# Transformer layer with rotary attention, gated convolution, feed-forward block and two norms

A Trainium2 kernel in Tile, and a series of changes to it. Each change is traced through the code, then its result is given.

The kernel streams packed weights from `wpack` in chunks of up to 2048 columns into `raws`, and splits each unit into a high part `h`, mostly on ScalarE, and a low part `l`, mostly on VectorE, so that three TensorE products (`mm3`) stand for one precise product. `slot` functions place these splits a look-ahead set per slot in front of the products and interleave them with the stages of attention, convolution, gating and the feed-forward block. Large buffers share tags of the one-slot pool `big`, the split weights use 11 slots each of `wh` and `wl`, and the raw chunks after the early ones use four slots. Reads and writes of each tile are ordered by the semaphores that the framework derives from the written order, and a tile takes its slot at its first write. The last four `down` rows have their row mean removed through `negmean`, so that the mean for the final normalization of the second token half is known before their products.

## The inputs

The reference program's inputs, by name, type and shape:

~~~text
x: float32 [1, 256, 1024]
positions: int32 [1, 256]
w_in: float32 [1, 1024, 5120]
b_gate: float32 [1, 2048]
w_attn_out: float32 [1, 512, 1024]
conv_w_mix: float32 [1, 3, 512]
w_conv_out: float32 [1, 512, 1024]
w_o: float32 [1, 1024, 1024]
ln1_g: float32 [1, 1024]
ln1_b: float32 [1, 1024]
w_up: float32 [1, 1024, 5632]
conv_w_ffn: float32 [1, 3, 5632]
w_down: float32 [1, 2816, 1024]
ln2_g: float32 [1, 1024]
ln2_b: float32 [1, 1024]
~~~

## The kernel

This version passes the check below. Parts that the changes do not touch are left out, as marked.

~~~python
import math
from contextlib import ExitStack
import concourse.bass as bass
import concourse.tile as tile
from concourse import mybir
from concourse._compat import with_exitstack
F32 = mybir.dt.float32
F32R = mybir.dt.float32r
BF16 = mybir.dt.bfloat16
I32 = mybir.dt.int32
U16 = mybir.dt.uint16
AF = mybir.ActivationFunctionType
ALU = mybir.AluOpType
P = 128
S = 256
D = 1024
KT = D // P
H = 8
HD = 64
AW = 512
CW = 512
DFF = 2816
NP = DFF // P
ALPHA = 2.0 ** 0.25
EPS = 1e-5
SCALE = 1.0 / math.sqrt(HD)
NEG = -1e30
INV_FREQ = [1.0, 0.1939227432012558, 0.03760603070259094, 0.007292664609849453,
            0.0014142135623842478, 0.00027424818836152554, 5.318295734468848e-05,
            1.0313385246263351e-05]
TWO_PI = 6.283185307179586
PI_LO = 3.1415925
MAGIC = 12582912.0
def two_pi_parts(n, bits):
    parts, rest = [], TWO_PI
    for _ in range(n):
        e = math.floor(math.log2(rest))
        q = 2.0 ** (e - bits + 1)
        c = math.floor(rest / q) * q
        parts.append(c)
        rest -= c
    parts.append(rest)
    return parts
CHUNK = 2048
PIECES = {0: (0, 256, 512, 768, 1280, 1792), 1: (0, 768, 1792), **{c: (0, 1024, 2048) for c in range(36, 40)}}
OFF_B, OFF_C, OFF_H, OFF_G = 3 * AW, 3 * AW + CW, 3 * AW + 2 * CW, 3 * AW + 3 * CW
TAIL = 8
LAST = 4
DOWNS = {3: 2, 4: 1, 5: 2, 6: 2, 7: 1, 8: 2, 9: 2, 10: 2}
def ffn_order():
    out, d = [], 0
    for c in range(NP // 2):
        out.extend(("up", c, v) for v in range(4))
        for _ in range(DOWNS.get(c, 0)):
            out.append(("dn", d, 0))
            d += 1
    out.extend(("dn", i, 0) for i in range(d, NP))
    assert d == NP - TAIL
    return out
def plan():
    chunks, units, first = [], [], {}
    def chunk(*us):
        c, off = len(chunks), 0
        chunks.append([])
        for k, n, blocks in us:
            chunks[c].append(len(units))
            units.append((c, off, k, n, blocks))
            off += k * n
        assert off <= CHUNK
    def mark(name):
        first[name] = len(units)
    def rows(w, k):
        chunk(*[(1, D, [(w, k + u, k + u + 1, 0, D)]) for u in range(2)])
# ... lines 74 to 120 left out
def layer_kernel(ctx: ExitStack, tc: tile.TileContext, x, wpack, cpack, b_gate, ln1_g, ln1_b, ln2_g, ln2_b, out):
    nc = tc.nc
    cst = ctx.enter_context(tc.tile_pool(name="cst", bufs=1))
    big = ctx.enter_context(tc.tile_pool(name="big", bufs=1))
    wp = ctx.enter_context(tc.tile_pool(name="wp", bufs=1))
    tmp = ctx.enter_context(tc.tile_pool(name="tmp", bufs=1))
    psum = ctx.enter_context(tc.tile_pool(name="psum", bufs=4, space=bass.MemoryType.PSUM))
    single = ExitStack()
    ps_pool = single.enter_context(tc.tile_pool(name="qk", bufs=2, space=bass.MemoryType.PSUM))
    ctx.enter_context(tc.manual_schedule())
    def acc_bank(name):
        return psum.tile([P, 512], F32, tag="acc", name=name)
    def ps_bank(name):
        return ps_pool.tile([P, 512], F32, tag="ps", name=name)
    def scratch(shape, name, bufs=None, tag="scr"):
        return tmp.tile(shape, F32, tag=tag, name=name, bufs=bufs or 5)
    halves = None
    xr = None
    RAW_BUFS, HL_BUFS = 4, 11
    RAW_HOMES = {4: "d8", 5: "e8", 6: "rows", 7: "x"}
    EARLY = RAW_BUFS + len(RAW_HOMES)
# ... lines 142 to 146 left out
    def issue_dma(c):
        c = min([c] + hold)
        while len(raws) <= c and len(raws) < len(chunks):
            i = len(raws)
            if i in RAW_HOMES:
                t = big.tile([P, CHUNK], F32, tag=RAW_HOMES[i], name=f"raw{i}")
            else:
                t = wp.tile([P, CHUNK], F32, tag="raw", name=f"raw{i}", bufs=RAW_BUFS)
            raws.append(t)
            for j, (a, b, off) in enumerate(blocks[i]):
                queue = nc.scalar if i == 0 and j % 2 else nc.sync
                queue.dma_start(t[:, a:b], wpack[off:off + P * (b - a)].rearrange("(p n) -> p n", p=P))
    def issue_ready():
        while len(raws) < len(chunks) and all(units[u]["l"] is not None for u in chunks[len(raws) - RAW_BUFS]):
            n = len(raws)
            issue_dma(n)
            if len(raws) == n:
                return
    def load_xr():
        nonlocal xr
        xr = big.tile([P, 2, D], F32, tag="x", name="xr")
        nc.sync.dma_start(xr, x[0].rearrange("(t p) d -> p t d", p=P))
    LAST_UNITS = [U["dn", i] for i in range(NP - LAST, NP)]
    negmean = cst.tile([P, LAST], F32, name="negmean")
    def alloc(u, part, tag):
        k, n = units[u]["shape"]
        units[u][part] = wp.tile([P, k, n], F32R, tag=tag, name=f"{tag}{u}", bufs=HL_BUFS)
    def split_start(u):
        issue_dma(units[u]["chunk"] + RAW_BUFS - 1)
        alloc(u, "h", "wh")
        alloc(u, "l", "wl")
        return units[u]["h"], units[u]["l"]
    def split_h(u):
        issue_dma(units[u]["chunk"] + RAW_BUFS - 1)
        alloc(u, "h", "wh")
        if u in LAST_UNITS:
            j = LAST_UNITS.index(u)
            nc.scalar.activation(units[u]["h"], raw_of(u), AF.Identity, bias=negmean[:, j:j + 1])
        else:
            nc.scalar.activation(units[u]["h"], raw_of(u), AF.Copy)
        if u + MEAN_AHEAD in LAST_UNITS:
            row_mean(u + MEAN_AHEAD)
    MEAN_AHEAD = 3
    def row_mean(u):
        j = LAST_UNITS.index(u)
        raw = raw_of(u)[:, 0]
        nc.scalar.activation(raw, raw, AF.Copy, accum_out=negmean[:, j:j + 1])
        nc.gpsimd.tensor_scalar(negmean[:, j:j + 1], negmean[:, j:j + 1], -1.0 / D, None, op0=ALU.mult)
    def split_l(u):
        alloc(u, "l", "wl")
        if u in LAST_UNITS:
            j = LAST_UNITS.index(u)
            nc.vector.scalar_tensor_tensor(units[u]["l"], raw_of(u), negmean[:, j:j + 1], units[u]["h"].bitcast(F32),
                                           op0=ALU.add, op1=ALU.subtract)
        else:
            nc.vector.tensor_tensor(units[u]["l"], raw_of(u), units[u]["h"].bitcast(F32), op=ALU.subtract)
    def raw_of(u):
        un = units[u]
        k, n = un["shape"]
        return raws[un["chunk"]][:, un["off"]:un["off"] + k * n].rearrange("p (k n) -> p k n", k=k)
    def split_part(u, k0, k1, eng=None):
        un = units[u]
        hl_split(un["h"][:, k0:k1], un["l"][:, k0:k1], raw_of(u)[:, k0:k1], eng)
    def split(u, eng=None):
        if u < len(units) and units[u]["h"] is None:
            split_start(u)
            split_part(u, 0, units[u]["shape"][0], eng)
        elif u < len(units) and units[u]["l"] is None:
            split_l(u)
    def low(l, src, h):
        nc.vector.tensor_tensor(l, src, h.bitcast(F32), op=ALU.subtract)
    def hl_split(h, l, src, eng=None):
        nc.scalar.activation(h, src, AF.Copy)
        (eng or nc.vector).tensor_tensor(l, src, h.bitcast(F32), op=ALU.subtract)
    issue_dma(1)
    warm = acc_bank("warm")
    def warm_up(n):
        some = nc.const_aps.tensor(1.0, (P, P), BF16)
        for i in range(n):
            nc.tensor.matmul(warm[:, 0:P], some, some, start=True, stop=True)
    warm_up(28)
    mask = scratch([P, 512], "mask", tag="fc", bufs=2)
    for c in range(3):
        nc.gpsimd.memset(mask[:, c * P:(c + 1) * P], 0.0)
    nc.gpsimd.affine_select(out=mask[:, 256:384], in_=mask[:, 256:384], compare_op=ALU.is_ge, fill=NEG, base=0,
                            pattern=[[-1, P]], channel_multiplier=1)
    nc.gpsimd.affine_select(out=mask[:, 0:128], in_=mask[:, 0:128], compare_op=ALU.is_ge, fill=NEG, base=0,
                            pattern=[[-1, P]], channel_multiplier=1)
    MASK = [mask[:, 0:128], mask[:, 128:384]]
    PCOL = [slice(0, 128), slice(128, 384)]
    neghalf = cst.tile([P, 1], F32, name="neghalf")
    nc.gpsimd.memset(neghalf, -0.5)
    neghalf2 = cst.tile([P, 1], F32, name="neghalf2")
    invf = cst.tile([P, 8], F32, name="invf")
    for i, f in enumerate(INV_FREQ):
        nc.gpsimd.memset(invf[:, i:i + 1], f)
    consts = cst.tile([P, 146 + 2 * KT], F32, name="consts")
    nc.sync.dma_start(consts, cpack)
    posi = consts[:, 144:146].bitcast(I32)
    LN1G, LN1B = (consts[:, 146 + i * KT:146 + (i + 1) * KT] for i in range(2))
    xT = big.tile([P, KT, 2, S], F32R, tag="xT", name="xT")
    xh, xl = xT[:, :, 0], xT[:, :, 1]
    def w_ffn(tap, j):
        return consts[:, tap * 44 + j:tap * 44 + j + 1]
    def w_mix(tap, j):
        return consts[:, 132 + tap * 4 + j:133 + tap * 4 + j]
    cs = cst.tile([P, 2, 2, 8], F32, name="cs")
    RT = {}
    def rope_tables(part):
# ... lines 256 to 259 left out
        if part == 1:
            n, r = RT["n"], RT["r"]
            for c in parts[1:]:
                nc.vector.scalar_tensor_tensor(r, n, -c, r, op0=ALU.mult, op1=ALU.add)
            nc.vector.tensor_scalar(r[:, 0], r[:, 0], math.pi / 2, None, op0=ALU.add)
            nc.vector.tensor_scalar(r, r, PI_LO, -PI_LO, op0=ALU.min, op1=ALU.max)
# ... lines 266 to 270 left out
        nc.vector.tensor_tensor(ang, posf[:, :, None].to_broadcast([P, 2, 8]),
                                invf[:, None, :].to_broadcast([P, 2, 8]), op=ALU.mult)
        n = RT["n"] = temps[:, 18:50].rearrange("p (f t i) -> p f t i", f=2, t=2)
        r = RT["r"] = temps[:, 50:82].rearrange("p (f t i) -> p f t i", f=2, t=2)
        for f, ph in ((0, 0.25), (1, 0.0)):
            nc.vector.tensor_scalar(n[:, f], ang, 1.0 / TWO_PI, ph, op0=ALU.mult, op1=ALU.add)
        nc.vector.tensor_scalar(n, n, MAGIC, MAGIC, op0=ALU.add, op1=ALU.subtract)
        for f in range(2):
            nc.vector.scalar_tensor_tensor(r[:, f], n[:, f], -parts[0], ang, op0=ALU.mult, op1=ALU.add)
    def mm3(o, ah, al, bh, bl, start, stop):
        nc.tensor.matmul(o, ah, bh, start=start, stop=False)
        nc.tensor.matmul(o, ah, bl, start=False, stop=False)
        nc.tensor.matmul(o, al, bh, start=False, stop=stop)
    def unit_rows(u, k0, banks, ah, al, first, last, ts=(0, 1)):
        un = units[u]
        nk = un["shape"][0]
        for t in ts:
            for k in range(nk):
                mm3(banks[t], ah[:, k0 + k, t * P:(t + 1) * P], al[:, k0 + k, t * P:(t + 1) * P],
                    un["h"][:, k, :], un["l"][:, k, :], first and k == 0, last and k == nk - 1)
    LA = 4
    MIXW = (0, 0, 0, 0)
    MIXS = (10, 10, 8, 11)
    YH = (5, 6, 7, 8, 8, 9, 10, 10, 11, 11, 12, 13, 13, 14, 14, 15, 16, 17, 17, 18, 18, 18, 18, 18)
    YL = (4, 5, 6, 7, 8, 8, 9, 10, 10, 11, 11, 11, 12, 13, 13, 14, 14, 16, 17, 17, 18, 18, 18, 18)
    QK = [ps_pool.tile([P, 2, AW], F32, tag="qk", name=f"qk{t}") for t in range(2)]
    qkH = qkHT = None
    qkT = big.tile([P, 2, 2, KT, P], F32R, tag="b16", name="qkT")
    vpt = big.tile([P, 3584], F32R, tag="c16", name="vpt")
    vp = vpt[:, 0:2048].rearrange("p (t g n) -> p t g n", t=2, g=4)
    PT = vpt[:, 2048:3584].rearrange("p (a j n) -> p a j n", a=2, j=2)
    aT = yT = None
    def qk_plain(t, m):
        nonlocal qkH
        if qkH is None:
            qkH = big.tile([P, 2, 2, 2 * AW], U16, tag="rows", name="qkH")
# ... lines 307 to 321 left out
    def qk_transpose(t):
        nonlocal qkHT
        if qkHT is None:
            qkHT = big.tile([P, 2, 16, P], U16, tag="x", name="qkHT")
        nc.sync.dma_start_transpose(qkHT[:, t], qkH[:, t].rearrange("p w n -> p (w n)"))
    QW = {}
# ... lines 328 to 335 left out
    def qk_part(a, e, t):
        return qkT[:, a, t].rearrange("p (m g) q -> p m (g q)", m=2)[:, :, e * 256:(e + 1) * 256]
    def qk_h(e, t):
        nc.scalar.activation(qk_part(0, e, t), QW[e, t], AF.Copy)
    def qk_l(e, t):
        low(qk_part(1, e, t), QW[e, t], qk_part(0, e, t))
    SB, SM, PR = {}, {}, {}
# ... lines 343 to 355 left out
    def masked(p):
        st = tmp.tile([P, 16], F32, tag="st", name=f"st{p}", bufs=4)
        if p == 2:
            SM["late"] = big.tile([P, 2, 2, 384], F32, tag="rows", name="sm23")
# ... lines 360 to 386 left out
    def words(p):
        return PR[p][0].rearrange("p j n -> p (j n)").bitcast(U16).rearrange("p (n h) -> p h n", h=2)
    def probs_halves(p):
        nonlocal halves
        if p == 0:
            halves = big.tile([P, 2, 1536], U16, tag="x", name="halves")
        nc.vector.tensor_copy(halves[:, 0].rearrange("p (h n) -> p h n", h=2), words(p))
    def probs_T(p):
        nc.sync.dma_start_transpose(halves[:, 1].rearrange("p (m q) -> p m q", q=P), halves[:, 0])
    def probs_words(p):
        src = halves[:, 1].rearrange("p (h n) -> p h n", h=2)
        if STEPS["wE"][p]:
            nc.vector.tensor_copy(words(p), src)
        else:
            nc.scalar.activation(words(p).rearrange("p h n -> p n h"), src.rearrange("p h n -> p n h"), AF.Copy)
    def probs_h(p):
        nc.scalar.activation(PT[:, 0], PR[p][0], AF.Copy)
    def probs_l(p):
        low(PT[:, 1], PR[p][0], PT[:, 0])
    def attend(p):
# ... lines 407 to 411 left out
    def attend_out(p):
        PR[p, "c"] = [scratch([P, 2, S], f"ac{p}_{j}") for j in range(2)]
        for j in range(2):
            nc.scalar.activation(PR[p, "c"][j][0:HD], PR[p, "o"][j][HD:P], AF.Copy)
    def attend_sum(p):
        c, o = PR[p, "c"], PR[p, "o"]
        for j in range(2):
            nc.vector.tensor_tensor(c[0][j * HD:(j + 1) * HD], o[j][0:HD], c[j][0:HD], op=ALU.add)
        nc.vector.tensor_tensor(c[0][:, 0], c[0][:, 0], c[0][:, 1], op=ALU.add)
    def attend_h(p):
        nonlocal aT
        if aT is None:
            aT = big.tile([P, 4, 2, S], F32R, tag="d8", name="aT")
        nc.scalar.activation(aT[:, p, 0, :], PR[p, "c"][0][:, 0], AF.Copy)
    def attend_l(p):
        low(aT[:, p, 1, :], PR[p, "c"][0][:, 0], aT[:, p, 0, :])
    beside = {}
    def at(u, part, f, *a):
        beside.setdefault(u, {}).setdefault(part, []).append((f, a))
    def at_once(u, part, f, *a):
        beside.setdefault(u, {}).setdefault(part, []).insert(0, (f, a))
    done = {"h": 0, "l": 0}
    SPLIT_LAST = U[("up", 0)] + 2
    def slot(u, products=None):
        if products:
            products()
        mine = beside.pop(u, {})
        for f, a in mine.get("pe", []) + mine.get("act", []):
            f(*a)
        ahead = AHEAD[u - C0] if 0 <= u - C0 < len(AHEAD) else (LA + 1, LA)
        while done["h"] <= min(u + ahead[0], SPLIT_LAST):
            if units[done["h"]]["h"] is None:
                split_h(done["h"])
            done["h"] += 1
        for f, a in mine.get("act2", []) + mine.get("first", []):
            f(*a)
        while done["l"] <= min(u + ahead[1], SPLIT_LAST):
            if units[done["l"]]["l"] is None:
                split_l(done["l"])
            done["l"] += 1
        for f, a in mine.get("dve", []):
            f(*a)
    def v_parts(t):
        o = vp[:, t].rearrange("p g (a d) -> p g a d", d=HD)
        return o[:, :, 0:4:2], o[:, :, 1:4:2], banks[2][t].rearrange("p (g j d) -> p g j d", g=4, j=2)
    def evac_v():
        for t in range(2):
            h, _, b = v_parts(t)
            nc.scalar.activation(h, b, AF.Copy)
    def v_low(t):
        h, l, b = v_parts(t)
        low(l, b, h)
    def open_ps():
        nonlocal ps_pool
        single.close()
        ps_pool = single.enter_context(tc.tile_pool(name="ps", bufs=4, space=bass.MemoryType.PSUM))
    C0 = U[OFF_H]
    EARLY_SPLITS = C0 + 6
    STEPS = dict(vl=[3, 0],
             qw=[5, 7, 9, 13],
             qwE=[1, 1, 1, 0],
             qh=[7, 9, 11, 14],
             ql=[6, 9, 12, 16],
             s=[5, 11],
             m=[13, 17, 23, 24],
             e=[15, 21, 24, 31],
             n=[17, 23, 33, 37],
             w=[23, 25, 37, 43],
             wE=[0, 1, 0, 0],
             h=[24, 30, 38, 44],
             l=[25, 36, 39, 45],
             av=[13, 19, 22, 24],
             out=[26, 38, 44, 49],
             sum=[35, 42, 48, 51],
             ah=[41, 47, 50, 54],
             al=[44, 52, 53, 55],
             c1=[21, 35],
             c2a=[23, 26, 38, 41],
             c2d=[25, 29, 41, 44],
             c3=[35, 49],
# ... lines 492 to 504 left out
    AHEAD = list(zip(STEPS["lah"], STEPS["lal"]))
    def on(engine, step, f, *a):
        u, part = divmod(step, 2)
        at(C0 + u, (("act", "act2"), ("first", "dve"))[engine][part], f, *a)
    for t in range(2):
        at(C0, "first", rope, t)
        at(C0, "first", qk_transpose, t)
    for t in range(2):
        on(1, STEPS["vl"][t], v_low, t)
    at(C0 + 2, "first", open_ps)
    for i in range(4):
        on(STEPS["qwE"][i], STEPS["qw"][i], qk_words, i // 2, i % 2)
        on(0, STEPS["qh"][i], qk_h, i // 2, i % 2)
        on(1, STEPS["ql"][i], qk_l, i // 2, i % 2)
    for g in range(2):
        at(C0 + STEPS["s"][g], "pe", scores, (2 * g, 2 * g + 1))
    for p in range(4):
        on(1, STEPS["m"][p], masked, p)
        on(0, STEPS["e"][p], exps, p)
        on(1, STEPS["n"][p], normalize, p)
        on(1, STEPS["n"][p], probs_halves, p)
        on(1, STEPS["n"][p], probs_T, p)
        on(STEPS["wE"][p], STEPS["w"][p], probs_words, p)
        on(0, STEPS["h"][p], probs_h, p)
        on(1, STEPS["l"][p], probs_l, p)
        at(C0 + STEPS["av"][p], "pe", attend, p)
        on(0, STEPS["out"][p], attend_out, p)
        on(1, STEPS["sum"][p], attend_sum, p)
        on(0, STEPS["ah"][p], attend_h, p)
        on(1, STEPS["al"][p], attend_l, p)
    def x_split(k):
        issue_dma(max(k + RAW_BUFS - 1, min(k, RAW_BUFS) + EARLY - 1))
        if k == 1:
            nc.vector.tensor_copy(xh[:, k, :], raws[k][:, 0:S])
            low(xl[:, k, :], raws[k][:, 0:S], xh[:, k, :])
        else:
            hl_split(xh[:, k, :], xl[:, k, :], raws[k][:, 0:S])
    def qkv_split(k):
        if k < KT:
# ... lines 544 to 551 left out
    def qkv_weights(k, m):
        ua, ub = (units[U["qkv"] + 3 * k + 1 + e] for e in range(2))
        return (ub["h"][:, 0, :], ub["l"][:, 0, :]) if m == 2 else (ua["h"][:, m, :], ua["l"][:, m, :])
    banks = [[QK[t][:, m] for t in range(2)] for m in range(2)] + [[acc_bank(f"v{t}") for t in range(2)]]
    def qkv_passes(k, m, ts, ps):
        wh, wl = qkv_weights(k, m)
        for t in ts:
            for p in ps:
                nc.tensor.matmul(banks[m][t], (xl if p == 2 else xh)[:, k, t * P:(t + 1) * P], wl if p == 1 else wh,
                                 start=k == 0 and p == 0, stop=k == KT - 1 and p == 2)
    def low_last(k, m):
        for p in (0, 2, 1):
            qkv_passes(k, m, (0, 1), (p,))
    w0, wh0, wl0 = (a[:, 0] for a in (raw_of(1), *split_start(1)))
    def first_q(c, ps):
        cc = slice(c * 256, c * 256 + 256)
        for p in ps:
            for t in range(2):
                nc.tensor.matmul(banks[0][t][:, cc], (xl if p == 2 else xh)[:, 0, t * P:(t + 1) * P],
                                 (wl0 if p == 1 else wh0)[:, cc], start=c == 0 and p == 0, stop=False)
    issue_dma(EARLY - 1)
    nc.scalar.activation(xh[:, 0, :], raws[0][:, 0:S], AF.Copy)
    nc.vector.tensor_copy(wh0[:, 0:256], w0[:, 0:256])
    nc.vector.tensor_tensor(xl[:, 0, :], raws[0][:, 0:S], xh[:, 0, :].bitcast(F32), op=ALU.subtract)
    first_q(0, (0, 2))
    low(wl0[:, 0:256], w0[:, 0:256], wh0[:, 0:256])
    first_q(0, (1,))
    hl_split(wh0[:, 256:512], wl0[:, 256:512], w0[:, 256:512])
    first_q(1, (0, 2, 1))
    w1, h1, l1 = (a[:, 1] for a in (raw_of(1), units[1]["h"], units[1]["l"]))
    nc.scalar.activation(h1[:, 0:256], w1[:, 0:256], AF.Copy)
    nc.vector.tensor_copy(h1[:, 256:512], w1[:, 256:512])
    low(l1, w1, h1)
    low_last(0, 1)
    w2, h2, l2 = (a[:, 0] for a in (raw_of(2), *split_start(2)))
    nc.scalar.activation(h2[:, 0:256], w2[:, 0:256], AF.Copy)
    nc.vector.tensor_copy(h2[:, 256:512], w2[:, 256:512])
    low(l2, w2, h2)
    low_last(0, 2)
    qkv_split(1)
    qkv_split(2)
    for k in range(1, KT):
        for m in range(3):
            if KT - 3 <= k < KT - 1 and m < 2:
                split(C0 + 2 * (k - KT + 3) + m)
            if k == 1:
                low_last(k, m)
            elif k < KT - 1:
                qkv_passes(k, m, (0, 1), (0, 1, 2))
            elif m < 2:
                if m == 0:
                    for u in range(C0 + 4, EARLY_SPLITS):
                        split(u)
                qkv_passes(k, m, (0, 1), (0, 1, 2))
# ... lines 606 to 614 left out
    CB = {}
    z16 = big.tile([P, 4096], U16, tag="e8", name="z16")
    b16 = big.tile([P, 4096], U16, tag="d8", name="b16")
    def planes(a):
        return a.rearrange("p (w n) -> p w n", w=2)
    def h_copy(t):
        CB["z", t] = scratch([P, 512], f"cz{t}")
        nc.scalar.activation(CB["z", t], CB["h"][t], AF.Copy)
    def z_mul(t):
        nc.vector.tensor_tensor(CB["z", t], CB["c"][t], CB["z", t], op=ALU.mult)
    def z_halves(t):
        dst, src = planes(z16[:, t * 1024:(t + 1) * 1024]), CB["z", t].bitcast(U16).rearrange("p (n w) -> p w n", w=2)
        if STEPS["zhE"][t]:
            nc.vector.tensor_copy(dst, src)
        else:
            nc.scalar.activation(dst, src, AF.Copy)
    def turn(t, a):
        nc.sync.dma_start_transpose(a[:, 2048:].rearrange("p (m t q) -> p m t q", t=2, q=P)[:, :, t], a[:, t * 1024:(t + 1) * 1024])
    def turned(a, pr):
        return planes(a[:, 2048:])[:, :, pr * 512:(pr + 1) * 512].rearrange("p w (e s) -> p w e s", e=2)
    def join(eng, dst, src):
        if eng:
            nc.vector.tensor_copy(dst, src)
        else:
            nc.scalar.activation(dst.rearrange("p w e s -> p e s w"), src.rearrange("p w e s -> p e s w"), AF.Copy)
    def conv1(pr):
        z = CB["z", "T", pr] = scratch([P, 2, S + 2], f"z{pr}", tag="z", bufs=1)
        nc.vector.memset(z[:, :, 0:2], 0.0)
        dst = z.rearrange("p e s -> p (e s)").bitcast(U16).rearrange("p (e s w) -> p w e s", e=2, w=2)[:, :, :, 2:S + 2]
        join(STEPS["c1E"][pr], dst, turned(z16, pr))
    def b_halves(t):
        nc.scalar.activation(planes(b16[:, t * 1024:(t + 1) * 1024]), CB["b"][t].bitcast(U16).rearrange("p (n w) -> p w n", w=2), AF.Copy)
        turn(t, b16)
    def b_words(pr):
        CB["b", pr] = scratch([P, 2, S], f"cb{pr}")
        dst = CB["b", pr].rearrange("p e s -> p (e s)").bitcast(U16).rearrange("p (e s w) -> p w e s", e=2, w=2)
        join(STEPS["bjE"][pr], dst, turned(b16, pr))
    def conv2_act(pr, e):
        if e == 0:
            CB["t", pr] = scratch([P, 2, S], f"ct{pr}")
        nc.scalar.activation(CB["t", pr][:, e], CB["z", "T", pr][:, e, 2:S + 2], AF.Copy, scale=w_mix(2, 2 * pr + e))
    def conv2_dve(pr, e):
        z, t = CB["z", "T", pr], CB["t", pr]
        for tap in (1, 0):
            nc.vector.scalar_tensor_tensor(t[:, e], z[:, e, tap:S + tap], w_mix(tap, 2 * pr + e), t[:, e],
                                           op0=ALU.mult, op1=ALU.add)
    def conv3(pr):
        t = CB["t", pr]
        nc.vector.tensor_tensor(t, CB["b", pr], t, op=ALU.mult)
    def conv4_act(pr):
        nonlocal yT
        if yT is None:
            yT = big.tile([P, 4, 2, S], F32R, tag="e8", name="yT")
        nc.scalar.activation(yT[:, 2 * pr:2 * pr + 2, 0, :], CB["t", pr], AF.Copy)
    def conv4_dve(pr):
        low(yT[:, 2 * pr:2 * pr + 2, 1, :], CB["t", pr], yT[:, 2 * pr:2 * pr + 2, 0, :])
# ... lines 671 to 685 left out
    GB = {}
    gates = None
    def bias_load(nb):
        b = GB["bias", nb] = scratch([P, 512], f"bg{nb}", tag="fc", bufs=2)
        nc.sync.dma_start(b, bass.AP(tensor=b_gate.tensor, offset=b_gate.offset + nb * 512, ap=[[0, P], [1, 512]]))
    def gate_part(nb, t):
        return gates[:, t, nb * 512:(nb + 1) * 512]
    def gate_add(nb, t):
        nonlocal gates
        if gates is None:
            gates = big.tile([P, 2, 2 * D], F32, tag="b16", name="gates")
        nc.vector.tensor_tensor(gate_part(nb, t), GB[nb][t], GB["bias", nb], op=ALU.add)
    def gate(nb, t):
        nc.scalar.activation(gate_part(nb, t), gate_part(nb, t), AF.Sigmoid)
# ... lines 700 to 709 left out
    def load_ln(tag, name, vectors):
        t = big.tile([P, 2, D], F32, tag=tag, name=name)
        for i, g in enumerate(vectors):
            nc.sync.dma_start(t[:, i, :], bass.AP(tensor=g.tensor, offset=g.offset, ap=[[0, P], [1, D]]))
        return t
    def load_ln1():
        nonlocal ln1
        ln1 = load_ln("rows", "ln1", (ln1_g, ln1_b))
# ... lines 718 to 723 left out
    mT = big.tile([P, 2, KT, S], F32R, tag="c16", name="mT")
    mix16 = big.tile([P, 4, 2, 1024], U16, tag="xT", name="mix16")
    Y0, W0 = U["co", 0], U["wo"]
    M = {}
    def mix_mul(t, nh, e):
        m = M[t, nh, "m", e] = scratch([P, 512], f"m{t}{nh}{e}")
        nc.vector.tensor_tensor(m, gate_part(2 * e + nh, t), M.pop((t, nh, e)), op=ALU.mult)
    def mix_add(t, nh):
        m = M[t, nh, "m", 0]
        nc.vector.tensor_tensor(m, m, M.pop((t, nh, "m", 1)), op=ALU.add)
    def mix_half(t, nh, turned):
        return mix16[:, 2 * t + nh, turned]
    def mix_halves(t, nh):
        nc.scalar.activation(planes(mix_half(t, nh, 0)), M.pop((t, nh, "m", 0)).bitcast(U16).rearrange("p (n w) -> p w n", w=2), AF.Copy)
        nc.sync.dma_start_transpose(mix_half(t, nh, 1).rearrange("p (m q) -> p m q", q=P), mix_half(t, nh, 0))
# ... lines 739 to 744 left out
    def mix_part(a, t, nh):
        return mT[:, a, 4 * nh:4 * nh + 4, t * P:(t + 1) * P]
    def mix_h(t, nh):
        nc.scalar.activation(mix_part(0, t, nh), M[t, nh, "w"].rearrange("p (j t) -> p j t", t=P), AF.Copy)
    def mix_l(t, nh):
        low(mix_part(1, t, nh), M[t, nh, "w"].rearrange("p (j t) -> p j t", t=P), mix_part(0, t, nh))
# ... lines 751 to 758 left out
    Y = {}
    def y_at(s, part, f, *a):
        Y.setdefault((s, part), []).append((f, a))
# ... lines 762 to 796 left out
    pairs = ctx.enter_context(tc.tile_pool(name="pairs", bufs=2, space=bass.MemoryType.PSUM))
    def ps_pair(name):
        return pairs.tile([P, 2, 512], F32, tag="pair", name=name)
    def norm_stats(r, stats, pieces):
        mv = tmp.tile([P, 4], F32, tag="mv", name="mv", bufs=4)
        nc.vector.bn_aggr(mv[:, 0:2], stats[:, 0:pieces, :])
        nc.gpsimd.tensor_tensor(mv[:, 3:4], mv[:, 1:2], neghalf, op=ALU.pow)
        return mv
    def norm_apply(o, r, mv, g, b):
        nc.vector.scalar_tensor_tensor(o, r, mv[:, 0:1], g, op0=ALU.subtract, op1=ALU.mult)
        nc.vector.scalar_tensor_tensor(o, o, mv[:, 3:4], b, op0=ALU.mult, op1=ALU.add)
    x1 = big.tile([P, 2, D], F32, tag="d8", name="x1")
    x1T = big.tile([P, KT, 2, S], F32R, tag="xT", name="x1T")
    def with_eps(stats):
        nc.vector.tensor_scalar(stats[:, 0, 2:3], stats[:, 0, 2:3], EPS * D, None, op0=ALU.add)
    def residual(t, nh, bank, res, r, stats, piece, c0, c1):
        nc.vector.scalar_tensor_tensor(r[:, c0:c1], res[:, t, c0:c1], ALPHA, bank[:, c0 - nh * 512:c1 - nh * 512],
                                       op0=ALU.mult, op1=ALU.add)
        nc.vector.bn_stats(stats[:, piece, :], r[:, c0:c1])
        if piece == 0:
            with_eps(stats)
    def wo_rows(k, t, banks, nhs=(0, 1)):
        un = units[U["wo"] + k]
        for nh in nhs:
            mm3(banks[nh], mT[:, 0, k, t * P:(t + 1) * P], mT[:, 1, k, t * P:(t + 1) * P],
                un["h"][:, 0, nh * 512:(nh + 1) * 512], un["l"][:, 0, nh * 512:(nh + 1) * 512], k == 0, k == 7)
    r1 = [xr[:, t] for t in range(2)]
    st1 = [tmp.tile([P, 4, 6], F32, tag="stats", name=f"stats{t}", bufs=2) for t in range(2)]
# ... lines 825 to 827 left out
            wo_rows(4 * (k // 4) + 2 * (k % 2) + i, 0, banks, (k // 2 % 2,))
        y_slot(16 + k, Y0 + YH[16 + k], Y0 + YL[16 + k])
        if k == 3:
            nc.scalar.activation(neghalf2, neghalf, AF.Silu)
        if k == 5:
            residual(0, 0, banks[0], xr, r1[0], st1[0], 0, 0, 512)
    residual(0, 1, banks[1], xr, r1[0], st1[0], 1, 512, 1024)
    mv0 = norm_stats(r1[0], st1[0], 2)
    assert not beside
    banks = [acc_bank(f"o1{nh}") for nh in range(2)]
    u0 = U[("up", 0)]
    for k in range(4):
        wo_rows(k, 1, banks)
    X1_PIECES = (0, 256, 512, D)
    X1H = {}
    mv1 = [mv0]
    def x1_half(t, i, turned):
        if t not in X1H:
            X1H[t] = big.tile([P, 2, 2048], U16, tag="e8", name=f"x1h{t}")
        return X1H[t][:, turned, 2 * X1_PIECES[i]:2 * X1_PIECES[i + 1]]
    def norm_part(t, i, between=None, *a):
        cc = slice(X1_PIECES[i], X1_PIECES[i + 1])
        if t == 0:
            norm_apply(x1[:, t, cc], r1[t][:, cc], mv1[t], ln1[:, 0, cc], ln1[:, 1, cc])
        else:
            nc.vector.tensor_scalar(x1[:, t, cc], r1[t][:, cc], mv1[t][:, 0:1], mv1[t][:, 3:4], op0=ALU.subtract, op1=ALU.mult)
        if between:
            between(*a)
        nc.scalar.activation(x1_half(t, i, 0).rearrange("p (w n) -> p w n", w=2),
                             x1[:, t, cc].bitcast(U16).rearrange("p (n w) -> p w n", w=2), AF.Copy)
        nc.sync.dma_start_transpose(x1_half(t, i, 1).rearrange("p (m q) -> p m q", q=P), x1_half(t, i, 0))
    def x1_high(t, i):
        n = X1_PIECES[i + 1] - X1_PIECES[i]
        js = slice(X1_PIECES[i] // P, X1_PIECES[i + 1] // P)
        w = scratch([P, n], f"x1w{t}{i}")
        nc.scalar.activation(w.bitcast(U16).rearrange("p (n w) -> p n w", w=2),
                             x1_half(t, i, 1).rearrange("p (w n) -> p n w", w=2), AF.Copy)
        ts, w = slice(t * P, (t + 1) * P), w.rearrange("p (j t) -> p j t", t=P)
        for j in range(js.start, js.stop) if t else ():
            o = w[:, j - js.start]
            nc.scalar.activation(o, o, AF.Identity, scale=LN1G[:, j:j + 1], bias=LN1B[:, j:j + 1])
        nc.scalar.activation(x1T[:, js, 0, ts], w, AF.Copy)
        return x1T[:, js, 1, ts], w, x1T[:, js, 0, ts]
    FT = {}
    PB = {}
    def f_tile(i):
        g = i // 8
        if g not in FT:
            FT[g] = big.tile([P, 8, 2, S], F32R, tag=("b16", "c16", "b16")[g], name=f"f{g}")
        return FT[g][:, i % 8]
    def ffn1_act(i):
        PB["c", i] = scratch([P, 2, S], f"fc{i}", tag="fc", bufs=2)
        for a, j in ((0, i), (1, NP + i)):
            nc.scalar.activation(PB["c", i][:, a], PB[i][:, a * S:(a + 1) * S], AF.Copy, scale=w_ffn(2, j))
    def ffn1_dve(i):
        pb = PB[i]
        for a, j in ((0, i), (1, NP + i)):
            c = PB["c", i][:, a]
            nc.vector.scalar_tensor_tensor(c[:, 1:S], pb[:, a * S:a * S + S - 1], w_ffn(1, j), c[:, 1:S],
                                           op0=ALU.mult, op1=ALU.add)
            nc.vector.scalar_tensor_tensor(c[:, 2:S], pb[:, a * S:a * S + S - 2], w_ffn(0, j), c[:, 2:S],
                                           op0=ALU.mult, op1=ALU.add)
    def ffn2_act(i):
        PB["s", i] = scratch([P, S], f"fs{i}")
        nc.scalar.activation(PB["s", i], PB["c", i][:, 0], AF.Silu)
    def ffn2_dve(i):
        PB["f", i] = scratch([P, S], f"ff{i}")
        nc.vector.tensor_tensor(PB["f", i], PB.pop(("s", i)), PB.pop(("c", i))[:, 1], op=ALU.mult)
    def ffn3_act(i):
        nc.scalar.activation(f_tile(i)[:, 0, :], PB["f", i], AF.Copy)
    def ffn3_dve(i):
        ft = f_tile(i)
        nc.vector.tensor_tensor(ft[:, 1, :], PB.pop(("f", i)), ft[:, 0, :].bitcast(F32), op=ALU.subtract)
    UT = {}
    def rows_halves(c, t):
        if c not in UT:
            UT[c] = big.tile([P, 4096], U16, tag=("rows", "x")[c % 2], name=f"up16_{c}")
# ... lines 905 to 917 left out
    def nothing(*_):
        pass
    def words_act(i):
        if JOIN[i] == 0:
            rows_words(i // 2, i % 2, 0)
    def words_dve(i):
        if JOIN[i] == 1:
            rows_words(i // 2, i % 2, 1)
    def rows_act(c):
        for t in range(2):
            rows_halves(c, t)
    JOIN = {i: 1 for i in range(NP)}
    FFN = ((nothing, nothing), (ffn1_act, ffn1_dve), (ffn2_act, ffn2_dve), (ffn3_act, ffn3_dve),
# ... lines 931 to 965 left out
    def block_rows(c, v, t, bank):
        unit_rows(U[("up", c)] + v, 2 * v, {t: bank}, x1T[:, :, 0], x1T[:, :, 1], v == 0, v == 3, ts=(t,))
    dacc = [[acc_bank(f"d{t}{nh}") for nh in range(2)] for t in range(2)]
    def down(i, ts=(0, 1), nhs=(0, 1)):
        un = units[U["dn", i]]
        ft = f_tile(i)
        for t in ts:
            for nh in nhs:
                mm3(dacc[t][nh], ft[:, 0, t * P:(t + 1) * P], ft[:, 1, t * P:(t + 1) * P],
                    un["h"][:, 0, nh * 512:(nh + 1) * 512], un["l"][:, 0, nh * 512:(nh + 1) * 512],
                    i == 0, i == (NP - 1 if t == 0 else NP - LAST - 1))
    def down_on(i, bank, c0, c1):
        un = units[U["dn", i]]
# ... lines 979 to 984 left out
    for kind, c, v in ffn_order()[8:]:
        seq.append(("u", (c, v), U[("up", c)] + v) if kind == "up" else ("d" if c < NP - TAIL else "t", c, U["dn", c]))
    tail_from = len(seq) - TAIL
    steps = {}
    def step(k, *stages):
        steps.setdefault(k, []).extend(stages)
    def tile_steps(k, i):
        step(k, (5, i))
        for st in (1, 2, 3):
            step(k + st, (st, i))
# ... lines 995 to 1002 left out
    for kind, i, u in seq:
        if u not in seen:
            seen.append(u)
        ahead_of.append(len(seen))
    done = {}
    def wanted(k, n):
        if k < half_steps:
            return min(16, (9, 9, 10)[k - 5] - (n == LA) if k < 8 else k + 3 - (n == LA))
        return ahead_of[min(len(seq) - 1, k + n)]
    def slot(k, stages):
        if k >= half_steps:
            issue_ready()
        for st, i in stages:
            FFN[st][0](i)
        la = LA + (k >= 18) + (k >= 22) + (k >= 30) + (k >= 56)
        while done["h"] < wanted(k, la + 1):
            split_h(seen[done["h"]])
            done["h"] += 1
        first = k >= tail_from + 2
        for st, i in stages if first else ():
            FFN[st][1](i)
        while done["l"] < wanted(k, la):
            split_l(seen[done["l"]])
            done["l"] += 1
        for st, i in () if first else stages:
            FFN[st][1](i)
    done.update(h=8, l=8)
    for c in range(4):
        issue_dma(units[u0 + 2 * c]["chunk"] + RAW_BUFS - 1)
    PB["rows", 0], PB["rows", 1] = ([ps_pair(f"u{c}_0")[:, 0], acc_bank(f"u{c}_1")] for c in range(2))
    hold.append(units[u0 + 16]["chunk"])
    for k, (kind, i, u) in enumerate(seq[:tail_from]):
        if k == half_steps:
            hold.clear()
        if kind == "h":
            c, v, t = i
            block_rows(c, v, t, PB["rows", c][t])
            if k == 5:
                low(*x1_high(1, 2))
            if k in (8, 9):
                rows_halves(k - 8, 0)
# ... lines 1044 to 1054 left out
        else:
            down(i)
        slot(k, steps.pop(k, []))
        if k == 40:
            ln2 = load_ln("e8", "ln2", (ln2_g, ln2_b))
    T0 = NP - TAIL
    for k in range(TAIL):
        if k == TAIL - 2:
            down(T0, (1,), (0,))
            down(T0 + 1, (1,), (0,))
        down(T0 + k, (0,), (0, 1) if k < TAIL - 2 else (0,))
        slot(tail_from + k, steps.pop(tail_from + k, []))
    assert not steps
    for k in range(TAIL - 2, TAIL):
        down(T0 + k, (0,), (1,))
    for nh in range(2):
        for k in range(2 - 2 * nh, TAIL - LAST):
            down(T0 + k, (1,), (nh,))
    sums = tmp.tile([P, 8], F32, tag="sums", name="sums", bufs=1)
    def seed(c, o, bank, cc):
        nc.vector.scalar_tensor_tensor(o, x1[:, 1, cc], ALPHA, bank, op0=ALU.mult, op1=ALU.add, accum_out=sums[:, c:c + 1])
    cols3 = (slice(0, 512), slice(512, 768), slice(768, D))
    pairs = [ps_pair(f"e{c}") for c in range(2)]
    tail_banks = (dacc[1][0], *(pair[:, 0, 0:256] for pair in pairs))
    r0 = x1[:, 0]
    stats = tmp.tile([P, 4, 6], F32, tag="stats", name="rstats", bufs=2)
# ... lines 1081 to 1084 left out
    for c in range(2):
        cc = slice(c * 512, (c + 1) * 512)
        norm_apply(r0[:, cc], r0[:, cc], mv, ln2[:, 0, cc], ln2[:, 1, cc])
        if c == 0:
            for e in (1, 2):
                seed(e, tail_banks[e], dacc[1][1][:, 256 * e - 256:256 * e], cols3[e])
            nc.vector.tensor_tensor(sums[:, 3:4], sums[:, 1:2], sums[:, 2:3], op=ALU.add)
            nc.vector.tensor_scalar(sums[:, 4:5], sums[:, 0:1], sums[:, 3:4], -1.0 / D, op0=ALU.add, op1=ALU.mult)
    nc.sync.dma_start(out[0, 0:P, :], r0)
    for bank, cc in zip(tail_banks, cols3):
        for i in range(NP - LAST, NP):
            down_on(i, bank, cc.start, cc.stop)
    res = wp.tile([P, CHUNK], F32, tag="raw", name="res", bufs=RAW_BUFS)
    stats = tmp.tile([P, 4, 6], F32, tag="stats", name="rstats1", bufs=2)
    mv = tmp.tile([P, 4], F32, tag="mv", name="mv", bufs=4)
    def scaled(c):
        nc.vector.scalar_tensor_tensor(res[:, cols3[c]], tail_banks[c], sums[:, 4:5], ln2[:, 0, cols3[c]],
                                       op0=ALU.add, op1=ALU.mult)
    for piece, bank in enumerate((tail_banks[0][:, 0:256], tail_banks[0][:, 256:512], *tail_banks[1:])):
        nc.vector.bn_stats(stats[:, piece, :], bank)
        if piece == 1:
            with_eps(stats)
        if piece in (1, 2):
            scaled(piece - 1)
    nc.vector.bn_aggr(mv[:, 0:2], stats)
    nc.gpsimd.tensor_tensor(mv[:, 3:4], mv[:, 1:2], neghalf, op=ALU.pow)
    scaled(2)
    for cc in (slice(0, 256), slice(256, 640), slice(640, D)):
        nc.vector.scalar_tensor_tensor(res[:, cc], res[:, cc], mv[:, 3:4], ln2[:, 1, cc], op0=ALU.mult, op1=ALU.add)
        nc.sync.dma_start(out[0, P:2 * P, cc], res[:, cc])
_INS = ['x', 'b_gate', 'ln1_g', 'ln1_b', 'ln2_g', 'ln2_b']
def packed(inputs):
    import numpy as np
    f = {k: np.asarray(v) for k, v in inputs.items()}
    mats = dict(xT=f["x"][0].T, w_in=f["w_in"][0], ao=f["w_attn_out"][0], co=f["w_conv_out"][0], w_o=f["w_o"][0],
                w_up=f["w_up"][0], w_dn=f["w_down"][0])
    chunks, units, _ = plan()
# ... lines 1122 to 1133 left out
def kernel(**inputs):
# ... lines 1135 to 1139 left out
    for name, a in {**{n: np.ascontiguousarray(inputs[n]) for n in _INS}, **packed(inputs)}.items():
        arrays[f"in_{name}"] = a
        aps[name] = nc.dram_tensor(f"in_{name}", a.shape, mybir.dt.from_np(a.dtype), kind="ExternalInput").ap()
    o = nc.dram_tensor("out_0", (1, S, D), F32, kind="ExternalOutput").ap()
# ... lines 1144 to 1148 left out
~~~

## The check

Each version is built for the chip and then run in the instruction-level simulator with its race detector on. The run must end, and the outputs must be finite and agree with the reference within bounds. A version can fail by a data race (a PSUM bank conflict among them), a semaphore race, a deadlock, NaN or inf, wrong values, a read of memory that it has not written, or a refusal by the build. The simulator fills memory that was never written with NaN and refuses most reads of bytes that still belong to an earlier tile. Tile gives a tile its slot at its first write; tiles of one tag take their slots in the order in which the code first writes them, while other ready work may be reordered; a deadlock over slots is found when the kernel is built.

## Change 1, to the kernel above

This one passes the check and is taken as given; some later changes start from it.

~~~diff
--- before.py
+++ after.py
@@ -42,7 +42,7 @@
     parts.append(rest)
     return parts
 CHUNK = 2048
-PIECES = {0: (0, 256, 512, 768, 1280, 1792), 1: (0, 768, 1792), **{c: (0, 1024, 2048) for c in range(36, 40)}}
+PIECES = {0: (0, 512, 768, 1280, 1792), 1: (0, 768, 1792), **{c: (0, 1024, 2048) for c in range(36, 41)}}
 OFF_B, OFF_C, OFF_H, OFF_G = 3 * AW, 3 * AW + CW, 3 * AW + 2 * CW, 3 * AW + 3 * CW
 TAIL = 8
 LAST = 4
@@ -168,6 +168,7 @@
         nc.sync.dma_start(xr, x[0].rearrange("(t p) d -> p t d", p=P))
     LAST_UNITS = [U["dn", i] for i in range(NP - LAST, NP)]
     negmean = cst.tile([P, LAST], F32, name="negmean")
+    unread = []
     def alloc(u, part, tag):
         k, n = units[u]["shape"]
         units[u][part] = wp.tile([P, k, n], F32R, tag=tag, name=f"{tag}{u}", bufs=HL_BUFS)
@@ -181,17 +182,12 @@
         alloc(u, "h", "wh")
         if u in LAST_UNITS:
             j = LAST_UNITS.index(u)
+            if j == 0:
+                unread.append(big.tile([P, D], F32, tag="x", name="unread"))
+            nc.scalar.activation(unread[0], raw_of(u)[:, 0], AF.Copy, scale=-1.0 / D, accum_out=negmean[:, j:j + 1])
             nc.scalar.activation(units[u]["h"], raw_of(u), AF.Identity, bias=negmean[:, j:j + 1])
         else:
             nc.scalar.activation(units[u]["h"], raw_of(u), AF.Copy)
-        if u + MEAN_AHEAD in LAST_UNITS:
-            row_mean(u + MEAN_AHEAD)
-    MEAN_AHEAD = 3
-    def row_mean(u):
-        j = LAST_UNITS.index(u)
-        raw = raw_of(u)[:, 0]
-        nc.scalar.activation(raw, raw, AF.Copy, accum_out=negmean[:, j:j + 1])
-        nc.gpsimd.tensor_scalar(negmean[:, j:j + 1], negmean[:, j:j + 1], -1.0 / D, None, op0=ALU.mult)
     def split_l(u):
         alloc(u, "l", "wl")
         if u in LAST_UNITS:
@@ -224,7 +220,7 @@
         some = nc.const_aps.tensor(1.0, (P, P), BF16)
         for i in range(n):
             nc.tensor.matmul(warm[:, 0:P], some, some, start=True, stop=True)
-    warm_up(28)
+    warm_up(31)
     mask = scratch([P, 512], "mask", tag="fc", bufs=2)
     for c in range(3):
         nc.gpsimd.memset(mask[:, c * P:(c + 1) * P], 0.0)
@@ -237,6 +233,9 @@
     neghalf = cst.tile([P, 1], F32, name="neghalf")
     nc.gpsimd.memset(neghalf, -0.5)
     neghalf2 = cst.tile([P, 1], F32, name="neghalf2")
+    ones32 = cst.tile([P, 2], F32, name="ones32")
+    nc.gpsimd.memset(ones32, 1.0)
+    ones = cst.tile([P, 2], F32R, name="ones")
     invf = cst.tile([P, 8], F32, name="invf")
     for i, f in enumerate(INV_FREQ):
         nc.gpsimd.memset(invf[:, i:i + 1], f)
@@ -573,11 +572,15 @@
     nc.scalar.activation(xh[:, 0, :], raws[0][:, 0:S], AF.Copy)
     nc.vector.tensor_copy(wh0[:, 0:256], w0[:, 0:256])
     nc.vector.tensor_tensor(xl[:, 0, :], raws[0][:, 0:S], xh[:, 0, :].bitcast(F32), op=ALU.subtract)
-    first_q(0, (0, 2))
-    low(wl0[:, 0:256], w0[:, 0:256], wh0[:, 0:256])
-    first_q(0, (1,))
-    hl_split(wh0[:, 256:512], wl0[:, 256:512], w0[:, 256:512])
-    first_q(1, (0, 2, 1))
+    first_q(0, (0,))
+    nc.scalar.activation(wh0[:, 256:512], w0[:, 256:512], AF.Copy)
+    first_q(1, (0,))
+    for c in range(2):
+        first_q(c, (2,))
+    for c in range(2):
+        cc = slice(c * 256, c * 256 + 256)
+        low(wl0[:, cc], w0[:, cc], wh0[:, cc])
+        first_q(c, (1,))
     w1, h1, l1 = (a[:, 1] for a in (raw_of(1), units[1]["h"], units[1]["l"]))
     nc.scalar.activation(h1[:, 0:256], w1[:, 0:256], AF.Copy)
     nc.vector.tensor_copy(h1[:, 256:512], w1[:, 256:512])
@@ -834,6 +837,7 @@
     residual(0, 1, banks[1], xr, r1[0], st1[0], 1, 512, 1024)
     mv0 = norm_stats(r1[0], st1[0], 2)
     assert not beside
+    nc.scalar.activation(ones, ones32, AF.Copy)
     banks = [acc_bank(f"o1{nh}") for nh in range(2)]
     u0 = U[("up", 0)]
     for k in range(4):
~~~

## Change 2, on top of change 1

~~~diff
--- before.py
+++ after.py
@@ -180,14 +180,18 @@
     def split_h(u):
         issue_dma(units[u]["chunk"] + RAW_BUFS - 1)
         alloc(u, "h", "wh")
-        if u in LAST_UNITS:
-            j = LAST_UNITS.index(u)
-            if j == 0:
-                unread.append(big.tile([P, D], F32, tag="x", name="unread"))
-            nc.scalar.activation(unread[0], raw_of(u)[:, 0], AF.Copy, scale=-1.0 / D, accum_out=negmean[:, j:j + 1])
-            nc.scalar.activation(units[u]["h"], raw_of(u), AF.Identity, bias=negmean[:, j:j + 1])
-        else:
+        if u not in LAST_UNITS:
             nc.scalar.activation(units[u]["h"], raw_of(u), AF.Copy)
+            return
+        j = LAST_UNITS.index(u)
+        if j == 0:
+            unread.append(big.tile([P, D], F32, tag="x", name="unread"))
+            row_mean(0)
+        nc.scalar.activation(units[u]["h"], raw_of(u), AF.Identity, bias=negmean[:, j:j + 1])
+        if j + 1 < LAST:
+            row_mean(j + 1)
+    def row_mean(j):
+        nc.scalar.activation(unread[0], raw_of(LAST_UNITS[j])[:, 0], AF.Copy, scale=-1.0 / D, accum_out=negmean[:, j:j + 1])
     def split_l(u):
         alloc(u, "l", "wl")
         if u in LAST_UNITS:
@@ -1022,7 +1026,7 @@
         while done["h"] < wanted(k, la + 1):
             split_h(seen[done["h"]])
             done["h"] += 1
-        first = k >= tail_from + 2
+        first = k >= tail_from - 1
         for st, i in stages if first else ():
             FFN[st][1](i)
         while done["l"] < wanted(k, la):
@@ -1065,14 +1069,13 @@
     for k in range(TAIL):
         if k == TAIL - 2:
             down(T0, (1,), (0,))
-            down(T0 + 1, (1,), (0,))
         down(T0 + k, (0,), (0, 1) if k < TAIL - 2 else (0,))
         slot(tail_from + k, steps.pop(tail_from + k, []))
     assert not steps
     for k in range(TAIL - 2, TAIL):
         down(T0 + k, (0,), (1,))
     for nh in range(2):
-        for k in range(2 - 2 * nh, TAIL - LAST):
+        for k in range(1 - nh, TAIL - LAST):
             down(T0 + k, (1,), (nh,))
     sums = tmp.tile([P, 8], F32, tag="sums", name="sums", bufs=1)
     def seed(c, o, bank, cc):
~~~

The change computes `negmean` columns 1 to 3 one unit ahead through `row_mean`, runs the vector stages before the low splits from `tail_from - 1`, and moves one `down` product later. Two things are to be checked: whether `row_mean(j + 1)` reads a raw chunk already issued and still held, and whether the earlier vector stages wait on nothing that needs a `split_l` written after them.

`split_h(u)` opens with `issue_dma(units[u]["chunk"] + RAW_BUFS - 1)`, three chunks beyond the current one. A `dn` row has D = 1024 columns and a chunk 2048, so `LAST_UNITS[j + 1]` lies in the same chunk or the next. Its slot can pass on only after its last use, and `row_mean(j + 1)` and both splits of that unit use it. The source of `row_mean(j + 1)` is issued and held. Columns 0 and 1 are filled at `j == 0`, 2 and 3 at the next two units, each before its own `Identity` split.

`seq` has 58 entries after at least ten "h" steps (`k in (8, 9)`), so `tail_from` is at least 60 and `la` is 8. Slot `tail_from - 1` lowers up to index `tail_from + 7`, the end of `seq`, and the slot before reached all but one. Only the low part of row 21 follows the vector stages, and only products of row 21 read it. The printed stages 1 to 3 use `PB` and `FT`, whose ScalarE halves are written earlier in the slot. The moved product, row 15 on `dacc[1][0]`, now comes from `range(1, 4)`, so it still enters once.

Verdict: it passes the check.

Result: the version passed the check.

## Change 3, to the kernel above

~~~diff
--- before.py
+++ after.py
@@ -526,7 +526,10 @@
         on(1, STEPS["n"][p], probs_T, p)
         on(STEPS["wE"][p], STEPS["w"][p], probs_words, p)
         on(0, STEPS["h"][p], probs_h, p)
-        on(1, STEPS["l"][p], probs_l, p)
+        if p:
+            on(1, STEPS["l"][p], probs_l, p)
+        else:
+            at(C0 + STEPS["l"][p], "first", probs_l, p)
         at(C0 + STEPS["av"][p], "pe", attend, p)
         on(0, STEPS["out"][p], attend_out, p)
         on(1, STEPS["sum"][p], attend_sum, p)
~~~

The change registers `probs_l(0)` with `at(C0 + STEPS["l"][p], "first", ...)`, while the other three calls keep `on`, which halves the step number. Two things are to be checked: whether `PT[:, 1]` holds the low parts of pass 0 when `attend(0)` reads it, and whether `PT[:, 0]` and `PR[0][0]` still hold pass 0 when `probs_l(0)` reads them.

`on` passes its step through `divmod(step, 2)`, while `at` takes `C0 + 25` as it stands. `STEPS["av"][0]` is 13, so `attend(0)` is written in the "pe" part of slot `C0 + 13`, twelve slots earlier. The only printed writer of `PT[:, 1]`, columns 2816 to 3583 of `vpt`, is `probs_l`. Steps 36, 39 and 45 put its passes 1 to 3 in slots `C0 + 18`, `C0 + 19` and `C0 + 22`, and pass 0 is now in `C0 + 25`. When `attend(0)` is reached, nothing has written that half. A dependency for this read needs an earlier write, so TensorE waits for none and reads 768 columns of `vpt` without contents. On a chip the pass would multiply leftover bytes.

`probs_h` rewrites `PT[:, 0]` at steps 30, 38 and 44, in slots `C0 + 15`, `C0 + 19` and `C0 + 22`. At `C0 + 25` that half holds pass 3, so `probs_l(0)` would also subtract the wrong high part from `PR[0][0]`. This second fault lies twelve slots behind the unwritten read, which is met first.

Verdict: it reads memory that it has not written, or goes out of bounds.

Result: the version read memory that it had not written, or went out of bounds.

~~~text
RuntimeError: Attempt to read data for sbuf tensor vpt_143 (id: 17) accessed memory that's partially uninitialized
~~~

## Change 4, on top of change 1

~~~diff
--- before.py
+++ after.py
@@ -168,7 +168,6 @@
         nc.sync.dma_start(xr, x[0].rearrange("(t p) d -> p t d", p=P))
     LAST_UNITS = [U["dn", i] for i in range(NP - LAST, NP)]
     negmean = cst.tile([P, LAST], F32, name="negmean")
-    unread = []
     def alloc(u, part, tag):
         k, n = units[u]["shape"]
         units[u][part] = wp.tile([P, k, n], F32R, tag=tag, name=f"{tag}{u}", bufs=HL_BUFS)
@@ -182,12 +181,17 @@
         alloc(u, "h", "wh")
         if u in LAST_UNITS:
             j = LAST_UNITS.index(u)
-            if j == 0:
-                unread.append(big.tile([P, D], F32, tag="x", name="unread"))
-            nc.scalar.activation(unread[0], raw_of(u)[:, 0], AF.Copy, scale=-1.0 / D, accum_out=negmean[:, j:j + 1])
             nc.scalar.activation(units[u]["h"], raw_of(u), AF.Identity, bias=negmean[:, j:j + 1])
         else:
             nc.scalar.activation(units[u]["h"], raw_of(u), AF.Copy)
+        if u + MEAN_AHEAD in LAST_UNITS:
+            row_mean(u + MEAN_AHEAD)
+    MEAN_AHEAD = 3
+    def row_mean(u):
+        j = LAST_UNITS.index(u)
+        raw = raw_of(u)[:, 0]
+        nc.scalar.activation(raw, raw, AF.Copy, accum_out=negmean[:, j:j + 1])
+        nc.gpsimd.tensor_scalar(negmean[:, j:j + 1], negmean[:, j:j + 1], -1.0 / D, None, op0=ALU.mult)
     def split_l(u):
         alloc(u, "l", "wl")
         if u in LAST_UNITS:
@@ -233,9 +237,6 @@
     neghalf = cst.tile([P, 1], F32, name="neghalf")
     nc.gpsimd.memset(neghalf, -0.5)
     neghalf2 = cst.tile([P, 1], F32, name="neghalf2")
-    ones32 = cst.tile([P, 2], F32, name="ones32")
-    nc.gpsimd.memset(ones32, 1.0)
-    ones = cst.tile([P, 2], F32R, name="ones")
     invf = cst.tile([P, 8], F32, name="invf")
     for i, f in enumerate(INV_FREQ):
         nc.gpsimd.memset(invf[:, i:i + 1], f)
@@ -478,7 +479,7 @@
              w=[23, 25, 37, 43],
              wE=[0, 1, 0, 0],
              h=[24, 30, 38, 44],
-             l=[25, 36, 39, 45],
+             l=[24, 36, 39, 45],
              av=[13, 19, 22, 24],
              out=[26, 38, 44, 49],
              sum=[35, 42, 48, 51],
@@ -837,7 +838,6 @@
     residual(0, 1, banks[1], xr, r1[0], st1[0], 1, 512, 1024)
     mv0 = norm_stats(r1[0], st1[0], 2)
     assert not beside
-    nc.scalar.activation(ones, ones32, AF.Copy)
     banks = [acc_bank(f"o1{nh}") for nh in range(2)]
     u0 = U[("up", 0)]
     for k in range(4):
@@ -1113,7 +1113,7 @@
     nc.vector.bn_aggr(mv[:, 0:2], stats)
     nc.gpsimd.tensor_tensor(mv[:, 3:4], mv[:, 1:2], neghalf, op=ALU.pow)
     scaled(2)
-    for cc in (slice(0, 256), slice(256, 640), slice(640, D)):
+    for cc in (slice(0, 384), slice(384, 768), slice(768, D)):
         nc.vector.scalar_tensor_tensor(res[:, cc], res[:, cc], mv[:, 3:4], ln2[:, 1, cc], op0=ALU.mult, op1=ALU.add)
         nc.sync.dma_start(out[0, P:2 * P, cc], res[:, cc])
 _INS = ['x', 'b_gate', 'ln1_g', 'ln1_b', 'ln2_g', 'ln2_b']
~~~

The change restores the in-place `row_mean` three units ahead, removes `unread` and `ones`, moves `probs_l(0)` from step 25 to 24, and recuts the final output slices. Two things are to be checked: whether `probs_l(0)` falls after `probs_h(0)` and before `attend(0)`, and whether `row_mean` finds its raw chunk issued and finishes `negmean` before the biased split reads it.

`divmod(24, 2)` is (12, 0), so `probs_l(0)` stands in "first" of slot `C0 + 12` and `probs_h(0)`, also step 24 but on ScalarE, in "act" of the same slot. `slot` runs "pe" and "act", then the high splits, then "act2" and "first". `probs_words(0)`, step 23, is in slot `C0 + 11`, and `attend(0)` in "pe" of slot `C0 + 13`. The order is words, high part, low part, product, and `probs_l(0)` waits on no ScalarE work written after it.

`split_h(u)` issues chunks up to three beyond its own before it calls `row_mean(u + MEAN_AHEAD)`. At 1024 columns a row and 2048 a chunk, three units further on is at most two chunks away. The `Copy` writes `raw` onto itself in fp32 and leaves the row sum in `negmean[:, j:j + 1]`, and GpSimd scales it by `-1.0 / D`. Both are written three units before the `Identity` split that takes the column as bias, so ScalarE waits for GpSimd there. The slices 0:384, 384:768 and 768:1024 cover `res` once, and no printed line reads the removed `ones`.

Verdict: it passes the check.

Result: the version passed the check.

## Change 5, on top of change 4

~~~diff
--- before.py
+++ after.py
@@ -42,7 +42,7 @@
     parts.append(rest)
     return parts
 CHUNK = 2048
-PIECES = {0: (0, 512, 768, 1280, 1792), 1: (0, 768, 1792), **{c: (0, 1024, 2048) for c in range(36, 41)}}
+PIECES = {0: (0, 256, 512, 768, 1280, 1792), 1: (0, 768, 1792), **{c: (0, 1024, 2048) for c in range(36, 40)}}
 OFF_B, OFF_C, OFF_H, OFF_G = 3 * AW, 3 * AW + CW, 3 * AW + 2 * CW, 3 * AW + 3 * CW
 TAIL = 8
 LAST = 4
@@ -224,7 +224,7 @@
         some = nc.const_aps.tensor(1.0, (P, P), BF16)
         for i in range(n):
             nc.tensor.matmul(warm[:, 0:P], some, some, start=True, stop=True)
-    warm_up(31)
+    warm_up(28)
     mask = scratch([P, 512], "mask", tag="fc", bufs=2)
     for c in range(3):
         nc.gpsimd.memset(mask[:, c * P:(c + 1) * P], 0.0)
@@ -479,7 +479,7 @@
              w=[23, 25, 37, 43],
              wE=[0, 1, 0, 0],
              h=[24, 30, 38, 44],
-             l=[24, 36, 39, 45],
+             l=[25, 36, 39, 45],
              av=[13, 19, 22, 24],
              out=[26, 38, 44, 49],
              sum=[35, 42, 48, 51],
@@ -1113,7 +1113,7 @@
     nc.vector.bn_aggr(mv[:, 0:2], stats)
     nc.gpsimd.tensor_tensor(mv[:, 3:4], mv[:, 1:2], neghalf, op=ALU.pow)
     scaled(2)
-    for cc in (slice(0, 384), slice(384, 768), slice(768, D)):
+    for cc in (slice(0, 256), slice(256, 640), slice(640, D)):
         nc.vector.scalar_tensor_tensor(res[:, cc], res[:, cc], mv[:, 3:4], ln2[:, 1, cc], op0=ALU.mult, op1=ALU.add)
         nc.sync.dma_start(out[0, P:2 * P, cc], res[:, cc])
 _INS = ['x', 'b_gate', 'ln1_g', 'ln1_b', 'ln2_g', 'ln2_b']
~~~

The change restores the earlier `PIECES`, the `warm_up` count of 28, step 25 for `probs_l(0)` and the earlier final output slices, keeping the reordered `first_q` products. Two things are to be checked: whether `probs_l(0)` in the `"dve"` part of its slot still precedes `attend(0)`, and whether the `PIECES` cuts in `blocks` agree with `wpack` and cover what `first_q` needs from `raws`.

`STEPS["l"][0]` is 25, and `divmod(25, 2)` gives slot `C0 + 12`, part "dve". `probs_h(0)`, step 24, is in "act" of that slot, which `slot` runs earlier, and `attend(0)` is in "pe" of slot `C0 + 13`. The next writer of `PT[:, 0]`, `probs_h(1)`, comes at step 30, slot `C0 + 15`. Both halves of `PT` therefore hold pass 0 for `attend(0)`.

The cuts 0, 256, 512, 768, 1280, 1792 are the `PIECES` line printed in the kernel above. `plan`, `issue_dma` and `packed` are untouched, so this line gives the printed kernel's own blocks and packing. `first_q` needs columns 0:256 for `xh` and `xl` and 256:768 for `wh0` and `wl0`, which are pieces 0, 1 and 2.

In the kept order `first_q(0, (0,))` carries the only `start` on each bank. By the Trainium skill's page "PSUM — Partial Sum Buffer" it clears the whole bank's bits, so `first_q(1, (0,))` overwrites columns 256:512 and later passes add. Each `low` precedes the pass with `p == 1` on its half.

Verdict: it passes the check.

Result: the version passed the check.

## Change 6, on top of change 1

~~~diff
--- before.py
+++ after.py
@@ -188,6 +188,14 @@
             nc.scalar.activation(units[u]["h"], raw_of(u), AF.Identity, bias=negmean[:, j:j + 1])
         else:
             nc.scalar.activation(units[u]["h"], raw_of(u), AF.Copy)
+        if u + MEAN_AHEAD in LAST_UNITS:
+            row_mean(u + MEAN_AHEAD)
+    MEAN_AHEAD = 3
+    def row_mean(u):
+        j = LAST_UNITS.index(u)
+        raw = raw_of(u)[:, 0]
+        nc.scalar.activation(raw, raw, AF.Copy, accum_out=negmean[:, j:j + 1])
+        nc.gpsimd.tensor_scalar(negmean[:, j:j + 1], negmean[:, j:j + 1], -1.0 / D, None, op0=ALU.mult)
     def split_l(u):
         alloc(u, "l", "wl")
         if u in LAST_UNITS:
@@ -1065,14 +1073,13 @@
     for k in range(TAIL):
         if k == TAIL - 2:
             down(T0, (1,), (0,))
-            down(T0 + 1, (1,), (0,))
         down(T0 + k, (0,), (0, 1) if k < TAIL - 2 else (0,))
         slot(tail_from + k, steps.pop(tail_from + k, []))
     assert not steps
     for k in range(TAIL - 2, TAIL):
         down(T0 + k, (0,), (1,))
     for nh in range(2):
-        for k in range(2 - 2 * nh, TAIL - LAST):
+        for k in range(1 - nh, TAIL - LAST):
             down(T0 + k, (1,), (nh,))
     sums = tmp.tile([P, 8], F32, tag="sums", name="sums", bufs=1)
     def seed(c, o, bank, cc):
~~~

The change adds the in-place `row_mean` three units ahead beside the existing `unread` computation of `negmean`, and moves one `down` product into the later loop. Two things are to be checked: whether each `negmean` column holds the negated row mean, counted once, when the biased split and `split_l` read it, and whether `dacc[1][0]` receives every tail row exactly once.

`row_mean(u)` leaves the row sum in `negmean[:, j:j + 1]` through `accum_out`, and GpSimd scales it. Three units later `split_h` runs the `unread` activation on the same row with `scale=-1.0 / D` and the same `accum_out` column. In the kernel above no printed line clears `negmean` and unwritten memory is NaN, so `accum_out` replaces its target. The column written last is the negated mean, counted once, and the write waits for GpSimd as a write after a write. The `Identity` split and `split_l(u)` of that unit are written after it. The in-place `Copy` gives `raw` its own fp32 values, and the row's chunk, at most two chunks on at two rows a chunk, lies within the three issued at the head of `split_h`.

`dacc[1][0]` takes row `T0` = 14 at `k == TAIL - 2`, then rows 15 to 17 from `range(1, 4)`, and `dacc[1][1]` takes rows 14 to 17 from `range(0, 4)`. Rows 18 to 21 come from the `down_on` loop over `tail_banks`, whose first entry is `dacc[1][0]`. Each tail row enters once.

Verdict: it passes the check.

Result: the version passed the check.

## Change 7, on top of change 4

~~~diff
--- before.py
+++ after.py
@@ -526,7 +526,10 @@
         on(1, STEPS["n"][p], probs_T, p)
         on(STEPS["wE"][p], STEPS["w"][p], probs_words, p)
         on(0, STEPS["h"][p], probs_h, p)
-        on(1, STEPS["l"][p], probs_l, p)
+        if p:
+            on(1, STEPS["l"][p], probs_l, p)
+        else:
+            at(C0 + STEPS["l"][p], "first", probs_l, p)
         at(C0 + STEPS["av"][p], "pe", attend, p)
         on(0, STEPS["out"][p], attend_out, p)
         on(1, STEPS["sum"][p], attend_sum, p)
~~~

The change registers `probs_l(0)` with `at` at `C0 + STEPS["l"][p]` in the `"first"` part, while the other passes keep `on`, which halves the step number. Two things are to be checked: whether `PT[:, 0]` still holds pass 0 when `probs_l(0)` subtracts it, and whether `PT[:, 1]` has been written for pass 0 when `attend(0)` reads it.

`probs_h(1)`, `probs_h(2)` and `probs_h(3)` have steps 30, 38 and 44, which `on` halves to slots `C0 + 15`, `C0 + 19` and `C0 + 22`. `STEPS["l"][0]` is 24 in the version it starts from, and `at` uses it whole, so `probs_l(0)` stands in "first" of slot `C0 + 24`. By then `PT[:, 0]` has been overwritten three times and holds pass 3, and the subtraction from `PR[0][0]` would be wrong. This fault is met second.

`attend(0)` is registered at `C0 + STEPS["av"][0]`, slot `C0 + 13`, eleven slots earlier. `PT[:, 1]` is columns 2816 to 3583 of `vpt`, and `probs_l` is its only printed writer. Its first call in slot order is now `probs_l(1)`, step 36, in slot `C0 + 18`. At `C0 + 13` the half has no write behind it. A read is ordered only after writes that the code places before it, so TensorE takes 768 columns of `vpt` that hold nothing. On a chip they would be leftover bytes in the product of pass 0.

Verdict: it reads memory that it has not written, or goes out of bounds.

Result: the version read memory that it had not written, or went out of bounds.

~~~text
RuntimeError: Attempt to read data for sbuf tensor vpt_145 (id: 17) accessed memory that's partially uninitialized
~~~
